# A change to a kernel

A Trainium2 kernel in Tile. Each change is traced through the code before it is run; then its result is given, and at the end why.

## The inputs

From the reference program:

~~~python
D_MODEL = 1024
BATCH = 1
SEQ = 512
DEPTH = 1
CTX_LEN = 256
GRID_W = 64
NORM_EPS = 1e-6
RW_HEAD = 64
RW_HEADS = D_MODEL // RW_HEAD
RW_DIM = RW_HEADS * RW_HEAD
RW_DECAY_LORA = 64
RW_AAA_LORA = 64
RW_GATE_LORA = 128
RW_GN_EPS = 64e-5
RW_COLS = 3 * RW_DIM + 2 * RW_DECAY_LORA + 2 * RW_AAA_LORA + RW_GATE_LORA
RW_SPLITS = (RW_DIM, 2 * RW_DIM, 3 * RW_DIM, 3 * RW_DIM + 2 * RW_DECAY_LORA, 3 * RW_DIM + 2 * RW_DECAY_LORA + 2 * RW_AAA_LORA)
SSM_DIM = 2 * D_MODEL
SSM_HEAD = 64
SSM_HEADS = SSM_DIM // SSM_HEAD
SSM_GROUPS = 4
SSM_HPG = SSM_HEADS // SSM_GROUPS
SSM_STATE = 128
SSM_CONV = 5
SSM_CHUNK = 128
SSM_BC = SSM_GROUPS * SSM_STATE
SSM_CONV_DIM = SSM_DIM + 2 * SSM_BC
SSM_COLS = SSM_DIM + SSM_CONV_DIM + 2 * SSM_HEADS
GATE_COLS = 2 * D_MODEL
N_IN = RW_COLS + SSM_COLS + GATE_COLS
IN_SPLITS = (RW_COLS, RW_COLS + SSM_COLS)
N_EXPERTS = 16
EXPERT_FF = 1024
EC_CAPACITY = 2
F32 = jnp.float32
kernel_name = 'hybrid_rwkv7_mamba2_ec_moe_dit_block'
~~~

The reference program's inputs, by name, type and shape:

~~~text
x: float32 [1, 512, 1024]
c: float32 [1, 1024]
ctx: float32 [1, 256, 1024]
c_ctx: float32 [1024]
ada_w: float32 [1, 1024, 6144]
ada_b: float32 [1, 6144]
norm1_pre: float32 [1, 1024]
norm1_post: float32 [1, 1024]
norm2_pre: float32 [1, 1024]
norm2_post: float32 [1, 1024]
w_in: float32 [1, 1024, 10688]
rw_mu: float32 [1, 2, 3456]
rw_w0: float32 [1, 2, 1024]
rw_w2: float32 [1, 2, 64, 1024]
rw_a0: float32 [1, 2, 1024]
rw_a2: float32 [1, 2, 64, 1024]
rw_g2: float32 [1, 128, 1024]
rw_kk: float32 [1, 1024]
rw_ka: float32 [1, 1024]
rw_rk: float32 [1, 16, 64]
rw_ln_w: float32 [1, 1024]
rw_ln_b: float32 [1, 1024]
ssm_conv_w: float32 [1, 3072, 5]
ssm_conv_b: float32 [1, 3072]
ssm_dt_bias: float32 [1, 2, 32]
ssm_a_log: float32 [1, 2, 32]
ssm_d: float32 [1, 32]
ssm_norm: float32 [1, 2048]
proj_a: float32 [1, 1024, 1024]
proj_b: float32 [1, 2048, 1024]
w_out: float32 [1, 1024, 1024]
router: float32 [1, 1024, 16]
exp_w1: float32 [1, 16, 1024, 1024]
exp_w3: float32 [1, 16, 1024, 1024]
exp_w2: float32 [1, 16, 1024, 1024]
~~~

## The kernel

This version passes the check below. Parts that the changes do not touch are left out, as marked.

~~~python
import itertools
import math
from contextlib import ExitStack
import concourse.bass as bass
import concourse.tile as tile
from concourse import mybir
F32 = mybir.dt.float32
F32R = mybir.dt.float32r
BF = mybir.dt.bfloat16
I32 = mybir.dt.int32
AF = mybir.ActivationFunctionType
OP = mybir.AluOpType
AX = mybir.AxisListType
# ... lines 14 to 16 left out
SEQ = 512
# ... lines 18 to 44 left out
ST = (0, 0, 2, 2, 2, 2, 2, 2, 1, 1, 0, 0, 0, 0, 0, 0)
# ... lines 46 to 78 left out
class Block:
    def __init__(self, tc, A, out):
        self.tc, self.nc, self.A, self.out = tc, tc.nc, A, out
    def consts(self, ctx):
# ... lines 83 to 85 left out
        self.ident = c.tile([128, 128], F32, name="ident")
# ... lines 87 to 97 left out
    def params(self, stage, ps, tag, g):
# ... lines 99 to 101 left out
        for name, ap in g:
# ... lines 103 to 105 left out
            where.append((name, r, n))
# ... lines 107 to 109 left out
        pt = ps.tile([128, 512], F32, name="pt", tag=tag, bufs=4)
        nc.tensor.transpose(pt[:, :r], stage[:r, :], self.ident[:r, :r])
# ... lines 112 to 128 left out
    def ada_rows(self, pool, psum, condT, g, m, tag, bufs):
        nc, A = self.nc, self.A
        ps = psum.tile([128, 512], F32, name="adaps", tag=tag, bufs=bufs)
        w = A["ada_w"][0]
        wt = []
        def load(kt):
            t = pool.tile([128, 2048], F32, name="adaw", tag="adaw", bufs=8 if g == 0 else 2)
            nc.sync.dma_start(t, w[kt * 128:(kt + 1) * 128, g * 2048:(g + 1) * 2048])
            wt.append(t)
# ... lines 138 to 142 left out
        for kt in range(KT):
            if kt + ahead < KT:
                load(kt + ahead)
            for q in range(4):
                nc.tensor.matmul(ps[32 * q:32 * q + m, :], condT[:, kt, :m], wt[kt][:, q * 512:(q + 1) * 512],
                                 start=(kt == 0), stop=(kt == KT - 1), skip_group_check=True, tile_position=(0, 32 * q))
# ... lines 149 to 152 left out
    def mod_T(self, psum, rows, tag, bufs):
        nc = self.nc
        pt = psum.tile([128, 4, 4, 32], F32, name="modT", tag=tag, bufs=bufs)
        for b in range(4):
            nc.tensor.transpose(pt[:, b].rearrange("p q r -> p (q r)"), rows[:, b * 128:(b + 1) * 128], self.ident)
        return pt
    def phase0(self, hl, hc):
# ... lines 160 to 165 left out
        with tc.tile_pool(name="p0", bufs=1) as p, tc.tile_pool(name="p0p", bufs=1, space=PSUM) as ps:
# ... lines 167 to 170 left out
            for name, src, nt in (("xl", A["x"], 4), ("xc", A["ctx"], 2)):
                for i in range(nt):
                    t = p.tile([128, D], F32, name=f"{name}{i}")
                    nc.scalar.dma_start(t, src[0, i * 128:(i + 1) * 128, :])
                    xn.append(t)
# ... lines 176 to 202 left out
            cut = slice(0, SEQ), slice(SEQ, TOK)
            for kt in range(KT):
                for r, t0, nt, _, _ in both:
                    pt = ps.tile([128, 512], F32, name="hT", tag="hT", bufs=4)
                    for i in range(nt):
                        nc.tensor.transpose(pt[:, i * 128:(i + 1) * 128], xn[t0 + i][:, kt * 128:(kt + 1) * 128], self.ident)
# ... lines 209 to 225 left out
            for kt in range(KT):
                for r, t0, nt, H, L in both:
# ... lines 228 to 230 left out
                    nc.scalar.activation(x, x, AF.Identity, bias=m[1], scale=m[0])
                    (nc.vector if r or kt % 4 == 3 else nc.gpsimd).tensor_sub(L[:, kt, :], x, H[:, kt, :].bitcast(F32))
                if kt == 4:
                    self.first.append(self.load_w(3200, 128))
    def late_params(self, pool, ps):
        A = self.A
        stage = pool.tile([128, 776], F32, name="stage", tag="t1", bufs=2)[:, :128]
        self.finish(self.params(stage, ps, "ra", [
            ("npre2", A["norm2_pre"]), ("w0", A["rw_w0"]), ("a0", A["rw_a0"]), ("kk", A["rw_kk"]), ("ka", A["rw_ka"]),
            ("rk", A["rw_rk"]), ("lnw", A["rw_ln_w"]), ("lnb", A["rw_ln_b"]), ("cb", A["ssm_conv_b"]), ("snorm", A["ssm_norm"])]))
# ... lines 241 to 264 left out
    def inproj_g(self, n, ctx, w):
# ... lines 266 to 269 left out
        for j, (w_, H) in enumerate(((hi, 0), (hi, 1), (lo, 0))):
# ... lines 271 to 279 left out
    def shift(self, dst, off, pl, pc, blk):
# ... lines 281 to 283 left out
        if pc is not None:
            parts.append((dst[:, 0:CTX], pc, CTX))
        for o, ps, n in parts:
# ... lines 287 to 289 left out
    def columns(self, t):
        t = t[:, 0:128].bitcast(I32)
        self.nc.gpsimd.iota(t, pattern=[[1, 128]], base=0, channel_multiplier=-1)
        return t
    def masks(self):
        nc, c = self.nc, self.c
        with self.tc.tile_pool(name="mk", bufs=1) as m:
            jp = self.columns(m.tile([128, 128], F32, name="jp"))
            nc.vector.tensor_scalar(self.ident, jp, 0.0, None, op0=OP.is_equal)
            si = m.tile([128, 128], I32, name="si")
# ... lines 300 to 302 left out
            nc.vector.tensor_copy(df, jp[:, 0:64])
# ... lines 304 to 307 left out
            nc.vector.tensor_scalar(mk[:, 0, 0], df, 0.0, None, op0=OP.is_gt)
            nc.vector.tensor_scalar(mk[:, 0, 1], df, 0.0, None, op0=OP.is_ge)
            nc.vector.tensor_scalar(mk[0:64, 1, 0], sf[0:64], 63.0, None, op0=OP.is_gt)
# ... lines 311 to 317 left out
    def setup1(self, pool, tp):
# ... lines 319 to 326 left out
        for i, n in enumerate(("w0", "a0")):
            nc.vector.tensor_scalar(self.wa[:, i], P[n][:, 0:16], 0.5, None, op0=OP.mult)
        nc.vector.memset(self.half, 0.5)
        self.pcs, self.PC = (self.const(192).rearrange("p (b d s) -> p b d s", d=2, s=12) for _ in range(2))
# ... lines 331 to 341 left out
    def zeros(self, pool):
        self.zb = pool.tile([128, 512], BF, name="zb")
        self.nc.vector.memset(self.zb, 0.0)
    def setup_conv(self, pool, tags):
        self.us, self.ctags = [], tags[1:]
        for i in range(2):
            u = pool.tile([128, 776], F32, name=f"u{i}", tag=tags[0], bufs=2)
            self.nc.gpsimd.memset(u, 0.0)
            self.us.append(u)
# ... lines 351 to 367 left out
    def low_in(self, pool, i, x, y):
        nc = self.nc
        H = [slice(0, 64), slice(64, 128)]
# ... lines 371 to 387 left out
    def conv(self, pool, b, w):
# ... lines 389 to 400 left out
        nc.scalar.activation(acc[:, s:s + n], u[:, s:s + n], AF.Identity, bias=P["cb"][:, b:b + 1], scale=cw[:, b, 0:1])
# ... lines 402 to 411 left out
    def zgate(self, pool, b, w, tag="zg", bufs=1):
        nc = self.nc
        z = b < 16
        pl, _ = yield from self.inproj_g(128, False, w)
# ... lines 416 to 425 left out
    def filler(self, pool, blocks):
# ... lines 427 to 442 left out
        for i, k in enumerate(blocks):
# ... lines 444 to 459 left out
    def rw_in(self, pool, z):
# ... lines 461 to 467 left out
        for j, (x, p) in enumerate(blocks):
# ... lines 469 to 471 left out
            else:
# ... lines 473 to 475 left out
                t.append(tile(TOK if x else SEQ, {8: "k", 16: "v", 0: "r"}[x]))
                self.shift(t[-1], CTX if x else 0, pl, pc, x + p)
                if x == 0:
                    self.kvr.append(t)
# ... lines 480 to 518 left out
        return ps.tile([128, SEQ], F32, name="ra", tag="ra"), ps.tile([128, CTX], F32, name="rac", tag="ra")
    def rw_head(self, pool, ps, p, f):
# ... lines 521 to 524 left out
        H = [slice(0, 64), slice(64, 128)]
        for i, n in enumerate(("rw_w2", "rw_a2")):
# ... lines 527 to 531 left out
        for d, h in enumerate(H):
# ... lines 533 to 537 left out
        for i0, n in ((0, 4), (4, 2)):
            pt = ps.tile([128, 4, 128], F32, name="pvt", tag="ra")
            for i in range(n):
                nc.tensor.transpose(pt[:, i], v[:, (i0 + i) * 128:(i0 + i + 1) * 128], self.ident)
# ... lines 542 to 554 left out
        nc.scalar.activation(rn, rn, AF.Ln)
        nc.scalar.activation(rn, rn, AF.Exp, scale=-0.5)
# ... lines 557 to 559 left out
    def rw_elem(self, pool, ps, p, d, f):
# ... lines 561 to 566 left out
        def low(i, bias):
            o = tile(TOK, "sa"[i], 1 + i)
            h = slice(64 * d, 64 * d + 64)
            pl, pc = self.two(ps)
            x = self.low[i, d]
            for q, c in ((pl, slice(CTX, TOK)), (pc, slice(0, CTX))):
# ... lines 573 to 575 left out
            nc.scalar.activation(o[:, CTX:], pl, AF.Tanh, bias=bias, scale=0.5)
            nc.scalar.activation(o[:, :CTX], pc, AF.Tanh, bias=bias, scale=0.5)
            if HE[i]:
                nc.scalar.activation(o, o, AF.Identity, bias=self.half, scale=0.5)
# ... lines 580 to 588 left out
        E = pool.tile([128, 12, 65], F32, name="E", tag="E", bufs=1)
        one, now, prev, end = ((slice(0, 1), slice(1, 65), slice(0, 64), 64) if d == 0 else
                               (slice(64, 65), slice(0, 64), slice(1, 65), 0))
        nc.gpsimd.memset(E[:, :, one], 1.0)
        nc.scalar.activation(E[:, :, now], ch(s), AF.Exp, scale=-C0)
        IE = tile(TOK, "IE")
        nc.scalar.activation(IE, s, AF.Exp, scale=C0)
        AR = self.tp.tile([128, 20, 64], F32, name="AR", tag="AR", bufs=2)
        if d == 0:
            nc.gpsimd.tensor_copy(self.pcs[:, p, d, :], E[:, :, end])
            nc.vector.tensor_mul(AR[:, 0:12], ch(nkk), E[:, :, prev])
            nc.vector.tensor_mul(AR[:, 12:20], ch(r), E[:, 4:12, now])
        else:
            nc.gpsimd.tensor_copy(self.pcs[:, p, d, 0:4], E[:, 3::-1, end])
            nc.gpsimd.tensor_copy(self.pcs[:, p, d, 4:12], E[:, 11:3:-1, end])
            nc.vector.tensor_mul(AR[:, 3::-1, ::-1], ch(nkk)[:, 0:4], E[:, 0:4, prev])
            nc.vector.tensor_mul(AR[:, 11:3:-1, ::-1], ch(nkk)[:, 4:12], E[:, 4:12, prev])
            nc.vector.tensor_mul(AR[:, 19:11:-1], ch(r), E[:, 4:12, now])
# ... lines 607 to 611 left out
        nc.scalar.activation(a, a, AF.Identity, scale=P["ka"][:, p:p + 1], bias=self.ka1[:, p:p + 1])
# ... lines 613 to 629 left out
    def rw_products(self, pool, ps, p, d, AR, BK, f, t2, last=False):
        nc = self.nc
        H = [slice(0, 64), slice(64, 128)]
# ... lines 633 to 639 left out
        Xs = [pool.tile([128, 20, 64], F32, name="X", tag="X", bufs=2) for _ in range(2)]
        for u0, m in ((0, 1), (4, 2), (8, 2)):
            pa = [ps.tile([128, 4, m, 64], F32, name="pab", tag="ra") for _ in range(2)]
# ... lines 643 to 650 left out
            for a, X in enumerate(Xs):
                o = X[:, 4:20].rearrange("p (x u) t -> p u x t", x=2)[:, u0 - 4:u0] if m > 1 else X[:, 0:4, None]
                nc.vector.tensor_mul(o, pa[a], self.mk[:, d, None, 0:m].to_broadcast([128, 4, m, 64]))
            f()
            f()
        for a, X in enumerate(Xs):
            xs = X.rearrange("q (g u) t -> q g (u t)", u=2)
            for b in range(2):
                q = 2 * d + b
                nc.sync.dma_start(self.d1[p % 3][:, 24 * q + 12 * a:24 * q + 12 * a + 12, :],
                                  X[32 * q:32 * q + 32, 0:12, 32 * b:32 * b + 32])
            nc.sync.dma_start(self.d3[p % 3][d, :, 12 * a:12 * a + 12], X[64 * d:64 * d + 32, 0:12, 32:64])
            nc.sync.dma_start(ALd[:, V[d], d, a].rearrange("g k t -> k g t"), xs[V[d], 0:6])
            nc.sync.dma_start(RBd[:, :, d, a].rearrange("g k t -> k g t"), xs[:, 6:10])
# ... lines 665 to 667 left out
        for g in range(3):
            pt = ps.tile([128, 4, 128], F32, name="pbt", tag="ra")
            for u in range(4):
                nc.tensor.transpose(pt[:, u], BK[:, chunk(4 * g + u)].rearrange("p x t -> p (x t)"), self.ident)
# ... lines 672 to 677 left out
    def tri(self, pool, p):
# ... lines 679 to 682 left out
        lo, hi = slice(0, 16), slice(16, 32)
        for i, (x, y) in enumerate(((lo, lo), (hi, hi), (lo, hi))):
            nc.sync.dma_start(Ad[:, i], d1[x, :, y].rearrange("s u t -> u s t"))
        prod = lambda n: pool.tile([96, 512], F32, name="pr", tag="pr", bufs=PRB)[:, :n]
        for s in range(14, -1, -1):
            n, r = 15 - s, slice(s + 1, 16)
            prv = prod(2 * n * n).rearrange("p (h c t) -> p h c t", h=2, t=n)
            nc.vector.tensor_mul(prv, T[:, :, r, r], Ad[:, 0:2, s, r][:, :, None, :].to_broadcast([96, 2, n, n]))
            nc.vector.reduce_sum(T[:, :, r, s], prv, axis=AX.X)
# ... lines 692 to 699 left out
        for c in range(0, 16, 2):
            n = c + 2
            prv = prod(32 * n).rearrange("p (c s t) -> p c s t", c=2, s=16)
            nc.vector.tensor_mul(prv, T[:, 1, c:c + 2, 0:n][:, :, None, :].to_broadcast([96, 2, 16, n]),
                                 Ad[:, 2, :, 0:n][:, None].to_broadcast([96, 2, 16, n]))
            nc.vector.reduce_sum(W[:, c:c + 2], prv, axis=AX.X)
            if c % 4:
                yield
        for s in range(0, 16, 2):
            n = 16 - s
            prv = prod(32 * n).rearrange("p (c s x) -> p c s x", c=16, s=2)
            nc.vector.tensor_mul(prv, W[:, :, s:16][:, :, None, :].to_broadcast([96, 16, 2, n]),
                                 U[:, s:s + 2, s:16][:, None].to_broadcast([96, 16, 2, n]))
            nc.vector.reduce_sum(Tf[:, 16:32, s:s + 2], prv, axis=AX.X)
# ... lines 714 to 718 left out
    def tri2(self, pool, ps, tag, p):
# ... lines 720 to 732 left out
        for _ in range(LAG if tag == "A" else 1):
            yield
        Xs = A21
        lo, hi = [[slice(64 * d + x, 64 * d + x + 32) for d in range(2)] for x in (0, 32)]
# ... lines 737 to 746 left out
        for u0 in (0, 12):
            px = ps.tile([128, 12, 32], F32, name="py", tag=tag)
# ... lines 749 to 768 left out
    def scan_load(self, t, p, g):
        nc = self.nc
        q = nc.scalar if p + g == 0 else nc.sync
        H = [slice(0, 64), slice(64, 128)]
# ... lines 773 to 792 left out
    def scan(self, pool, ps, p, side):
        nc = self.nc
        H = [slice(0, 64), slice(64, 128)]
# ... lines 796 to 798 left out
        mm = lambda o, w, x, f=True, l=True: nc.tensor.matmul(o, w, x, start=f, stop=l, skip_group_check=True)
# ... lines 800 to 802 left out
        for s in range(12):
# ... lines 804 to 810 left out
            if s == 3:
                for h in range(2):
                    y.append(ps.tile([128, 2, 256], F32, name=f"py{h}", tag="y", bufs=2))
                    mm(y[h].rearrange("p r t -> p (r t)"), self.zb[:, :128], self.zb)
# ... lines 815 to 827 left out
            if s < 11:
                pn = ctile()
                for d in range(2):
                    mm(pn[H[d]], self.ident[H[d], H[d]], SV[H[d], :, d, j], True, False)
# ... lines 832 to 843 left out
            if s < 11:
                for r, a, d in every:
                    mm(pn[H[d], r, a], BT[:, r, d, j, a], SV[:, r, d, j, a], False, True)
                for d in range(2):
                    o = SV[H[d], :, d, j + 1] if j < 1 else nxt[0][H[d], :, d, 0]
                    nc.vector.tensor_mul(o, pn[H[d]], self.PC[H[d], 2 * p:2 * p + 2, :, s:s + 1].to_broadcast([64, 2, 2, 64]))
# ... lines 850 to 852 left out
            for _ in range(SS if p == 0 else 1):
# ... lines 854 to 856 left out
    def rw_out(self, pool, ps, pp, py):
# ... lines 858 to 862 left out
        for h in range(2):
            nc.scalar.activation(ys[:, h], py[h], AF.Copy)
        yield
        for r in range(2):
            p, y = 2 * pp + r, ys[:, :, r]
            bon = tile("obon")
            nc.sync.dma_start(bon, self.bond[p])
            lg = pool.tile([128, 128], F32, name="lg", tag="lg", bufs=1)
            nc.sync.dma_start(lg, self.A["rw_g2"][0][:, p * 128:(p + 1) * 128])
            yield
            pm = psum()
            nc.tensor.matmul(half(pm), self.bones, y, start=True, stop=True)
            dv = tile("od")
            nc.vector.scalar_tensor_tensor(half(dv), half(pm), -1.0 / 64, y, op0=OP.mult, op1=OP.add)
            nc.scalar.activation(y, half(dv), AF.Square)
            yield
            pv = psum()
            nc.tensor.matmul(half(pv), self.bones, y, start=True, stop=True)
            sd = tile("osd")
            nc.scalar.activation(sd, pv, AF.Ln, bias=self.gneps, scale=1.0 / 64)
            nc.scalar.activation(sd, sd, AF.Exp, scale=-0.5)
            nc.vector.tensor_mul(dv, dv, sd)
            nc.scalar.activation(dv, dv, AF.Identity, bias=P["lnb"][:, p:p + 1], scale=P["lnw"][:, p:p + 1])
            nc.gpsimd.tensor_add(dv, dv, bon)
            yield
            pg = psum()
            nc.tensor.matmul(pg, lg, self.xg, start=True, stop=True)
            nc.vector.tensor_mul(dv, dv, pg)
            hl = pool.tile([128, 2, SEQ], F32R, name="ohl", tag="ohl", bufs=1)
            nc.scalar.activation(hl[:, 0], dv, AF.Copy)
            nc.vector.tensor_sub(hl[:, 1], dv, hl[:, 0].bitcast(F32))
            nc.gpsimd.dma_start(self.yad[p], hl.bitcast(F32))
# ... lines 895 to 910 stand in the diff
            nc.gpsimd.dma_start(self.dpar[64 * h:64 * h + 64, :],
                                bass.AP(tensor=A["ssm_d"].tensor, offset=A["ssm_d"].offset + h, ap=[[0, 64], [2, 16]]))
        self.CH = sp.tile([128, SEQ], F32R, name="CH")
        self.ecumT = sp.tile([128, 4, 64], F32, name="ecumT")
        self.dtT = sp.tile([128, 4, 64], F32, name="dtT")
        self.sfT = sp.tile([128, 6, 64], F32, name="sfT")
        self.dec = sp.tile([128, 4, 64], F32, name="dec")
        T = lambda n: p.tile([64, TOK], F32, name=n)
        x, u, w, s2, q = (T(f"dt{i}") for i in range(5))
        nc.sync.dma_start(x, self.dtd)
        prm = p.tile([64, 2], F32, name="dtprm")
        nc.sync.dma_start(prm[:, 0:1], A["ssm_dt_bias"][0].rearrange("d h -> (d h)")[:, None])
        nc.sync.dma_start(prm[:, 1:2], A["ssm_a_log"][0].rearrange("d h -> (d h)")[:, None])
        na = p.tile([64, 1], F32, name="dtna")
        nc.scalar.activation(na, prm[:, 1:2], AF.Exp)
        nc.vector.tensor_scalar(na, na, -1.0, None, op0=OP.mult)
        nc.vector.tensor_scalar(x, x, prm[:, 0:1], None, op0=OP.add)
        nc.scalar.activation(u, x, AF.Abs)
        nc.scalar.activation(u, u, AF.Exp, scale=-1.0)
        nc.vector.tensor_scalar(w, u, 2.0, None, op0=OP.add)
        nc.vector.reciprocal(w, w)
        nc.vector.tensor_mul(u, u, w)
        nc.vector.tensor_mul(s2, u, u)
        nc.vector.tensor_scalar(q, s2, 2.0 / 17, 2.0 / 15, op0=OP.mult, op1=OP.add)
        for k in (13, 11, 9, 7, 5, 3, 1):
            nc.vector.tensor_mul(q, q, s2)
            nc.vector.tensor_scalar(q, q, 2.0 / k, None, op0=OP.add)
        nc.vector.tensor_mul(q, q, u)
        dt = q
# ... lines 940 to 946 left out
        hf, hb = slice(0, 32), slice(32, 64)
        L, C = slice(CTX, TOK), slice(0, CTX)
        def scan(o, h, t, back):
            r = slice(None, None, -1) if back else slice(None)
            nc.vector.tensor_tensor_scan(o[h, t][:, r], m128[h, t], da[h, t][:, r], 0.0, OP.mult, OP.add)
        scan(cum, hf, L, False)
        scan(cum, hb, L, True)
        scan(opp, hf, L, True)
        scan(opp, hb, L, False)
        scan(opp, hf, C, True)
        scan(opp, hb, C, False)
        nc.vector.tensor_sub(opp, opp, da)
        nc.scalar.activation(opp, opp, AF.Exp)
        nc.vector.tensor_mul(opp, opp, dt)
        nc.vector.tensor_copy(self.CH[0:64], cum[:, L])
        nc.vector.tensor_sub(self.CH[64:128], cum[:, L], self.CH[0:64].bitcast(F32))
        end = p.tile([64, 4], F32, name="dtend")
        cc = cum[:, L].rearrange("p (c t) -> p c t", t=128)
        nc.vector.tensor_copy(end[hf], cc[hf, :, 127])
        nc.vector.tensor_copy(end[hb], cc[hb, :, 0])
        yield
        tile = lambda n: ps.tile([128, n, 64], F32, name="dtp", tag="A", bufs=1)
        pt = tile(4)
        for c in range(4):
            nc.tensor.transpose(pt[:, c], cum[:, CTX + 128 * c:CTX + 128 * c + 128], self.ident[0:64, 0:64])
        nc.scalar.activation(self.ecumT, pt, AF.Exp)
        nc.vector.tensor_scalar(self.ncumT, pt, -1.0, None, op0=OP.mult)
        yield
        pt = tile(4)
# ... lines 976 to 981 stand in the diff
            nc.tensor.transpose(pt[:, c], opp[:, 128 * c:128 * c + 128], self.ident[0:64, 0:64])
        nc.vector.tensor_copy(self.sfT, pt)
        yield
        pt = tile(4)
        for c in range(4):
            nc.tensor.matmul(pt[:, c], end[:, c:c + 1].to_broadcast([64, 128]), self.ident[0:64, 0:64], start=True, stop=True)
        nc.scalar.activation(self.dec, pt, AF.Exp)
    hd = staticmethod(lambda t: t.rearrange("p (e v) -> p e v", v=64))
    def per_head(self, t, i, d, g):
        return t[:, i, d * 32 + 8 * g:d * 32 + 8 * g + 8][:, :, None].to_broadcast([128, 8, 64])
    def ssd_prep(self, pool, ps, g):
        nc, hd = self.nc, self.hd
        any_ps = lambda: ps.tile([128, 512], F32, name="sps", tag="sps", bufs=2)
        Bc = pool.tile([128, TOK], F32, name="Bc", tag="Bc", bufs=1)
        nc.sync.dma_start(Bc, self.xd[16 + g])
        Cc = pool.tile([128, SEQ], F32, name="Cc", tag="Cc", bufs=1)
        nc.sync.dma_start(Cc, self.xd[20 + g][:, CTX:])
        xc = pool.tile([128, 4, TOK], F32, name="xc", tag="xc", bufs=1)
        for b in range(4):
            nc.sync.dma_start(xc[:, b], self.xd[4 * g + b])
        xt = pool.tile([128, 6, 512], F32, name="xt", tag="xt", bufs=2)
        Bt = pool.tile([128, 6, 128], F32, name="Bt", tag="Bt", bufs=1)
# ... lines 1004 to 1009 stand in the diff
            for i in range(n):
                nc.tensor.transpose(pt[:, i * 128:i * 128 + 128], Bc[:, (i0 + i) * 128:(i0 + i) * 128 + 128], self.ident)
            nc.scalar.activation(Bt[:, i0:i0 + n].rearrange("p i n -> p (i n)"), pt[:, :n * 128], AF.Copy)
            yield 512 * n
        for i in range(6):
            pt = any_ps()
            for b in range(4):
                nc.tensor.transpose(pt[:, b * 128:b * 128 + 128], xc[:, b, i * 128:i * 128 + 128], self.ident)
            nc.scalar.activation(xt[:, i], pt, AF.Copy)
            yield 2048
        pt = any_ps()
        for c in range(4):
# ... lines 1022 to 1027 stand in the diff
            hs = pool.tile([128, 4, 512], F32, name="hs", tag="hs", bufs=1)
            xss = []
            scaled = lambda i: self.ssd_scaled(pool, xt, i, d, g)
            xss = [scaled(0), scaled(1)]
            pt = any_ps()
            for i in range(2):
                nc.tensor.matmul(pt, Bt[:, i], xss[i], start=i == 0, stop=i == 1)
                xss.append(scaled(2 + cs[i]))
                yield 2048
            nc.scalar.activation(hs[:, cs[0]], pt, AF.Copy)
            for k in range(3):
                c, cn = cs[k], cs[k + 1]
                pt = any_ps()
                nc.tensor.matmul(pt, Bt[:, 2 + c], xss[2 + k], start=True, stop=True)
                if k == 0:
                    xss.append(scaled(2 + cs[2]))
                nc.gpsimd.tensor_mul(hd(hs[:, cn]), hd(hs[:, c]), self.per_head(self.dec, c, d, g))
                nc.vector.tensor_add(hs[:, cn], hs[:, cn], pt)
                yield 2048
            for k in range(4):
                c = cs[k]
                pt = any_ps()
                nc.tensor.matmul(pt, Cc[:, c * 128:c * 128 + 128], hs[:, c], start=True, stop=True)
                if d == 0:
                    nc.vector.tensor_mul(hd(yi[:, c]), hd(pt), self.per_head(self.ecumT, c, d, g))
                else:
# ... lines 1054 to 1059 stand in the diff
        self.nc.vector.tensor_mul(self.hd(xs), self.hd(xt[:, i]), self.per_head(self.sfT, i, d, g))
        return xs
# ... lines 1062 to 1113 stand in the diff
        while gen is not None and cols > 0:
            n = next(gen, None)
            if n is None:
                return
            cols -= n
            self.feed(n * self.mix)
    def ssd_out(self, pool, B, py, z, xk):
        nc, P = self.nc, self.P
        y = pool.tile([128, SEQ], F32, name="y2", tag="y2", bufs=2)
        nc.vector.scalar_tensor_tensor(y, xk, self.dpar[:, B:B + 1], py.rearrange("p c t -> p (c t)"), op0=OP.mult, op1=OP.add)
        nc.gpsimd.tensor_mul(y, y, z)
        if B == 0:
            nc.scalar.activation(self.sqs, y, AF.Square)
        else:
            sq = pool.tile([128, SEQ], F32, name="y2s", tag="y2s", bufs=1)
            nc.scalar.activation(sq, y, AF.Square)
            nc.gpsimd.tensor_add(self.sqs, self.sqs, sq)
        w = pool.tile([128, SEQ], F32, name="y2w", tag="y2w", bufs=1)
        nc.vector.tensor_scalar(w.rearrange("p (r c) -> p c r", r=ROWS), y.rearrange("p (c r) -> p c r", r=ROWS),
                                P["snorm"][:, B:B + 1], None, op0=OP.mult)
        hl = pool.tile([128, 2, SEQ], F32R, name="yhl", tag="yhl", bufs=1)
        nc.scalar.activation(hl[:, 0], w, AF.Copy)
        nc.vector.tensor_sub(hl[:, 1], w, hl[:, 0].bitcast(F32))
        nc.sync.dma_start(self.ybd[B], hl.bitcast(F32))
    def ssd_norm(self, pool, ps):
        nc = self.nc
        self.rsb = self.sqs
        tile = lambda: ps.tile([128, 512], F32, name="pss", tag="sps", bufs=2)
        pss = tile()
# ... lines 1143 to 1148 left out
        for i in range(4):
            nc.tensor.matmul(pss[:, i * 128:i * 128 + 128], rs[:, i:i + 1].to_broadcast([128, 128]), self.ident, start=True, stop=True)
        nc.vector.tensor_copy(self.rsb.rearrange("p (r c) -> p c r", r=ROWS), pss.rearrange("p (c r) -> p c r", r=ROWS))
    def load_ya(self, pool):
        ya = []
        for tag, n, bufs in (("xc", 3, 1), ("hs", 2, 1), ("xt", 3, 2)):
# ... lines 1155 to 1160 left out
    def project_a(self, ob, g, w):
# ... lines 1162 to 1164 left out
        for j, (x, h) in enumerate(((0, 0), (0, 1), (1, 0))):
# ... lines 1166 to 1170 left out
    def merge(self, hl, pool, ps):
# ... lines 1172 to 1190 left out
        wo = [hl.tile([128, KT, 512], F32R, name=f"wo{i}", tag=t) for i, t in enumerate(("hlH", "hlL"))]
        self.wo = [wo, self.wq]
        Wo = A["w_out"][0].rearrange("(k p) n -> p k n", p=128)
        def load_o(j):
            h, k = divmod(j, 4)
            ks = slice(2 * k, 2 * k + 2)
# ... lines 1197 to 1237 left out
    def merge_out(self, hl, pool, ps):
# ... lines 1239 to 1243 left out
        xn = [tile(D, "xn", 2) for _ in range(2)]
        H = [slice(0, 512), slice(512, 1024)]
        def project(i, ks, hs=(0, 1)):
            mH, mL = (self.mHL[:, i, j] for j in range(2))
            if po[i] is None:
                po[i] = [ps.tile([128, 512], F32, name="wo", tag="mp", bufs=5) for _ in range(2)]
# ... lines 1250 to 1256 left out
        def squares(xs):
            ss = tile(2, "oss", 4)
            for h in range(2):
                nc.scalar.activation(xn[1][:, 0:512], xs[h], AF.Square, accum_out=ss[:, h:h + 1])
            return ss
        def rsqrt2(dst, ss):
            v, y = tile(1, "rv", 2), tile(1, "ry", 2)
            nc.vector.tensor_scalar(ss[:, 0:1], ss[:, 0:1], ss[:, 1:2], 1.0 / D, op0=OP.add, op1=OP.mult)
            nc.scalar.activation(y, ss[:, 0:1], AF.Sqrt, bias=self.eps)
# ... lines 1266 to 1271 left out
        def residual(i):
            ss = squares(po[i])
            pg[i] = [tile(512, "pg", 2) for _ in range(2)]
# ... lines 1275 to 1283 left out
        def turn(i, s=iter(())):
            hT[i] = pool.tile([128, KT, 128], F32, name="hT2", tag="hT2", bufs=2)
            for h in range(2):
                p = ps.tile([128, 4, 128], F32, name="xT", tag="xT", bufs=2)
                for q in range(4):
                    nc.tensor.transpose(p[:, q], self.x1[:, i, h * 512 + q * 128:h * 512 + q * 128 + 128], self.ident)
# ... lines 1290 to 1331 left out
        for k in range(KT):
            nc.tensor.matmul(pl[:, 4], self.mod2[:, 1, k:k + 1].to_broadcast([128, 128]), rt[:, 1, k], start=k == 0, stop=k == KT - 1)
# ... lines 1334 to 1348 left out
        nc.scalar.activation(m[:, 4:5], self.eps, AF.Exp)
        b = lambda t: t[:, :, None].to_broadcast([128, 4, 16])
        nc.vector.reduce_max(m[:, 0:4], aff, axis=AX.X)
        nc.vector.tensor_sub(aff, aff, b(m[:, 0:4]))
        nc.scalar.activation(aff, aff, AF.Exp)
        nc.vector.reduce_sum(m[:, 4:8], aff, axis=AX.X)
# ... lines 1355 to 1358 left out
        for i in range(4):
            if i > 1:
                xn.append(tile(D, "xn", 2))
# ... lines 1362 to 1364 left out
    def warm(self, ps, tag, bufs, n):
        if n:
            t = ps.tile([128, 512], F32, name="warm", tag=tag, bufs=bufs)
            for _ in range(n):
                self.nc.tensor.matmul(t[:, 0:128], self.ident, self.ident, start=True, stop=True)
    def ada_late(self, pool, gi):
# ... lines 1371 to 1381 left out
        for q in range(2):
            pr = slice(32 * (gq + q), 32 * (gq + q) + 1)
            cs = slice(q * 512, q * 512 + 512)
            e = [pool.tile([128, 512], F32, name="aext", tag="aext", bufs=2) for _ in range(2)]
            nc.sync.dma_start(e[0][pr, :512], A["ada_b"][:, gc + q * 512:gc + q * 512 + 512])
            nc.sync.dma_start(e[1][pr, :512], A[post][:, cs])
            nc.vector.tensor_add(e[0][pr, :512], e[0][pr, :512], rows[pr])
            nc.vector.tensor_mul(e[0][pr, :512], e[0][pr, :512], e[1][pr, :512])
            nc.sync.dma_start(self.Gd[gi:gi + 1, cs], e[0][pr, :512])
        if gi == 1:
            nc.vector.scalar_tensor_tensor(self.mod2[:, 0], self.mod2[:, 0], 1.0, P["npre2"], op0=OP.add, op1=OP.mult)
    def w_src(self, i):
        e, j = divmod(i, 12)
        q = j // 2
        name, ks, fs = "exp_w2", slice(2 * j - 16, 2 * j - 14), slice(0, D)
        if j < 8:
            name, ks = ("exp_w1", "exp_w3")[j % 2], slice(2 * q, 2 * q + 2)
            if e == 15:
                ks, fs = slice(4 * (q % 2), 4 * (q % 2) + 4), slice(512 * (q // 2), 512 * (q // 2) + 512)
# ... lines 1401 to 1406 left out
    def w_load(self, i, ts, pin=False):
# ... lines 1408 to 1413 left out
        for j, t in enumerate(ts):
            pin(self.nc.sync.dma_start(t.rearrange("p a (b f) -> p (a b) f", b=k // 2), src[:, n * j:n * j + n]))
        return [ts[0][:, 0], ts[-1][:, ts[-1].shape[1] - 1]]
    def route_in(self, rp, pool):
# ... lines 1418 to 1424 left out
        nc.vector.scalar_tensor_tensor(self.rt[:, 0], self.rt[:, 1], -.5, self.mod2[:, 0, :, None].to_broadcast([128, KT, 16]),
                                       op0=OP.mult, op1=OP.mult)
        self.G1 = pool.tile([128, D], F32, name="G1", tag="G1")
        nc.sync.dma_start(self.G1, self.Gd[0:1, :].to_broadcast([128, D]))
        for i in range(4):
            nc.sync.dma_start(self.x1[:, i], A["x"][0, i * 128:i * 128 + 128, :])
    def route(self, pool, op, ps):
        nc = self.nc
        pa = ps.tile([16, SEQ], F32, name="paf", tag="paf", bufs=1)
        for i in range(4):
            nc.tensor.transpose(pa[:, i * 128:i * 128 + 128], self.aff[:, i], self.ident)
# ... lines 1436 to 1438 left out
        upto, all_, sel = (t[:, 0, 128 * j:128 * j + 64].bitcast(BF) for j in range(3))
        sel = sel[:, 0:64].rearrange("p (i e) -> p i e", e=16)
        nc.vector.tensor_scalar(upto, self.columns(t[:, 1, 256:384]), 0.0, None, op0=OP.is_ge)
# ... lines 1442 to 1446 left out
        pt = ps.tile([128, 4, 16], F32, name="pps", tag="plg", bufs=1)
        for i in range(4):
            nc.tensor.transpose(pt[:, i], w[8][:, i * 128:i * 128 + 128], self.ident[0:16, 0:16])
        nc.vector.tensor_scalar(sel, pt, 0.0, None, op0=OP.is_lt)
        pp = ps.tile([128, 4, 16], F32, name="pos", tag="paf", bufs=1)
        for i in range(4):
            for j in range(i + 1):
                nc.tensor.matmul(pp[:, i], upto if j == i else all_, sel[:, j], start=j == 0, stop=j == i)
        rt = self.rp.tile([128, 2, KT, 16], F32R, name="rt2", tag="rt").rearrange("p j k e -> p (j k e)")
        posT = rt[:, 0:64].rearrange("p (i e) -> p i e", e=16)
        nc.vector.tensor_mul(posT, pp, sel)
# ... lines 1458 to 1465 left out
    def one_hot(self, o, e):
        n = list(o.shape)
        self.nc.vector.tensor_tensor(o, e[..., None].to_broadcast(n), self.slot[:, None, None, :].to_broadcast(n), op=OP.is_equal)
    def gather(self, ps, tags, h):
# ... lines 1470 to 1478 left out
        for kt in range(KT):
# ... lines 1480 to 1484 left out
            nc.scalar.activation(self.xe[h][:, kt].rearrange("p e s -> p (e s)"), pt, AF.Identity,
                                 bias=self.mod2[:, 1, kt:kt + 1], scale=self.mod2[:, 0, kt:kt + 1])
            yield
    def experts(self, slots, hl, rp, pool, ps):
# ... lines 1489 to 1507 left out
        ph, hid, hd, yf, O, Y, OH = {}, {}, {}, {}, {}, {}, {}
        def front(e, g=iter(()), fill=iter(()), steps=8 * (1,)):
            ph[e] = [ps.tile([128, 512], F32, name="ph", tag="ph", bufs=2) for _ in range(2)]
            for k in range(4):
                w1, w3 = take(12 * e + 2 * k), take(12 * e + 2 * k + 1)
                for j in range(2):
                    next(g, None)
                    kt = 2 * k + j
                    x = self.xe[e // 4][:, kt, e % 4]
                    for f in range(2):
                        fs = slice(512 * f, 512 * f + 512)
                        nc.tensor.matmul(ph[e][f][0:64], x, w1[j][:, fs], start=kt == 0, stop=kt == 7, skip_group_check=True)
                        nc.tensor.matmul(ph[e][f][64:128], x, w3[j][:, fs], start=kt == 0, stop=kt == 7, skip_group_check=True)
                    for _ in range(steps[kt]):
                        next(fill, None)
            self.finish(fill)
            hid[e] = [hx[:, f] for f in range(2)]
            for f in range(2):
                nc.scalar.activation(hid[e][f], ph[e][f], AF.Copy)
        def front_last(fill, steps):
            e = 15
            ph[e] = [ps.tile([128, 512], F32, name="ph", tag="ph", bufs=2) for _ in range(2)]
            hid[e] = []
            for f in range(2):
                for q in range(2):
# ... lines 1533 to 1536 left out
                    for j in range(4):
                        kt = 4 * q + j
                        x, cs = self.xe[3][:, kt, 3], slice(512 * (j % 2), 512 * (j % 2) + 512)
                        nc.tensor.matmul(ph[e][f][0:64], x, w1[j // 2][:, cs], start=kt == 0, stop=kt == 7, skip_group_check=True)
                        nc.tensor.matmul(ph[e][f][64:128], x, w3[j // 2][:, cs], start=kt == 0, stop=kt == 7, skip_group_check=True)
                        for _ in range(steps[8 * f + kt]):
# ... lines 1543 to 1546 left out
                hid[e].append(hx[:, f])
                nc.scalar.activation(hid[e][f], ph[e][f], AF.Copy)
            for _ in fill:
                pass
            py = back(e)
            next(py)
# ... lines 1553 to 1555 left out
            next(py)
            gates(e)
            return self.finish(py)
        def twice(e):
            if e not in OH:
                o2 = OH[e] = self.op.tile([128, 4, 2, 64], F32R, name="o2", tag="o2", bufs=1)
                self.one_hot(o2, self.posT[:, :, e:e + 1].to_broadcast([128, 4, 2]))
            return OH.pop(e).rearrange("p i a s -> p i (a s)")
        def by_slot(e, o2):
            po = ps.tile([128, 512], F32, name="poh", tag="pt", bufs=2)
            for i in range(4):
                nc.tensor.transpose(po[:, i * 128:i * 128 + 128], o2[:, i].bitcast(F32), self.ident)
            O[e] = self.ys[:, 4 + e % 4]
            nc.scalar.activation(O[e], po, AF.Copy)
        def hidden(e, f):
            if not f:
                hd[e] = hx[:, 2].rearrange("p (k s) -> p k s", s=64)
            pt = ps.tile([128, 4, 128], F32, name="pht", tag="pt", bufs=2)
            for b in range(4):
                nc.tensor.transpose(pt[:, b], hid[e][f][:, b * 128:b * 128 + 128], self.ident)
# ... lines 1576 to 1578 left out
            nc.vector.tensor_mul(hd[e][:, 4 * f:4 * f + 4], sg, pt[:, :, 64:128])
        def gates(e):
# ... lines 1581 to 1584 left out
            nc.vector.reduce_sum(self.gate[:, e:e + 1], pg, axis=AX.X)
            if 3 < e < 15:
                by_slot(e, o2)
        def back(e):
            py = ps.tile([128, 512], F32, name="pye", tag="py", bufs=2)
            for k in range(4):
                w2 = take(12 * e + 8 + k)
                for j in range(2):
                    kt = 2 * k + j
                    for c in range(2):
                        nc.tensor.matmul(py[64 * c:64 * c + 64], hd[e][:, kt], w2[j][:, 512 * c:512 * c + 512],
                                         start=kt == 0, stop=kt == 7, skip_group_check=True)
                yield
            if e == 15:
                return py
            yf[e] = yfs.rearrange("p a (b f) -> p (a b) f", b=2)[:, e % 4]
            nc.scalar.activation(yf[e], py, AF.Copy, scale=self.gate[:, e:e + 1])
            if e > 6:
                split(e)
        def split(e):
            Y[e] = [self.ys[:, 2 * (e % 2) + h] for h in range(2)]
            for h, y in enumerate(Y[e]):
                own, other = slice(64 * h, 64 * h + 64), slice(64 - 64 * h, 128 - 64 * h)
                nc.scalar.activation(y[own], yf[e][own], AF.Copy)
                nc.vector.tensor_sub(y[other], yf[e][own], y[own].bitcast(F32))
        def scatter(grp):
            for i in range(4):
                for h in range(2):
                    pc = ps.tile([128, 512], F32, name="psc", tag="psc", bufs=2)
                    for k, e in enumerate(grp):
# ... lines 1615 to 1621 left out
        def tokens(dst, src, o2):
            pt = ps.tile([128, 512], F32, name="tok", tag="py", bufs=2)
            for i in range(4):
                for h in range(2):
                    nc.tensor.matmul(pt[64 * h:64 * h + 64], o2[:, i, 64 * h:64 * h + 64].bitcast(F32), src[:, i, 512 * h:512 * h + 512],
                                     start=i == 0, stop=i == 3, skip_group_check=True)
# ... lines 1628 to 1635 left out
        def inv_rms(dst, src):
            n = src.shape[1]
            y, v, w = (fin2[:, 1, 140 + 4 * j:140 + 4 * j + n] for j in range(3))
            nc.scalar.activation(y, src, AF.Sqrt, scale=1.0 / D, bias=self.eps)
# ... lines 1640 to 1655 left out
        def rows(r):
            for i in r:
                for c in range(2):
                    cs = slice(512 * c, 512 * c + 512)
                    a = self.acc[:, i, cs]
                    nc.vector.scalar_tensor_tensor(a, a, fin2[:, 1, 172 + i:173 + i], G[:, cs], op0=OP.mult, op1=OP.mult)
                    (nc.gpsimd if c or i < 3 else nc.vector).tensor_add(a, a, self.x1[:, i, cs])
# ... lines 1663 to 1666 left out
        for e in range(16):
# ... lines 1668 to 1678 left out
            elif e == 13:
                fin = self.op.tile([128, 4, 512], F32, name="fin", tag="xe0")
                fin2 = self.op.tile([128, 4, 512], F32, name="fin", tag="xe1")
                idx = fin2[:, 1, 176:177].bitcast(I32)
                G = fin2[:, 2:4].rearrange("p a f -> p (a f)")
                nc.gpsimd.dma_start(G, self.Gd[1:2, :].to_broadcast([128, D]))
                Gh, pairs, row, half = fin[:, 0], fin2[:, 1, 0:128], fin2[:, 1, 128:132], fin2[:, 1, 132:133]
                for h in range(2):
                    nc.gpsimd.dma_start(Gh[64 * h:64 * h + 64], self.Gd[1:2, 512 * h:512 * h + 512].to_broadcast([64, 512]))
                for h in range(2):
                    nc.vector.tensor_add(pairs[:, 64 * h:64 * h + 64], self.ident[:, 0:64], self.ident[:, 64:128])
# ... lines 1690 to 1696 left out
            elif e == 15:
# ... lines 1698 to 1701 left out
                with self.tc.manual_schedule(engines=set(ML)):
                    py = front_last(fill, ST)
                break
            front(e, g, fill, steps)
            for f in range(3):
                for _ in range(GB[f]):
# ... lines 1708 to 1720 left out
            self.finish(back(e))
        (x, a, y), g = (fin[:, i] for i in (1, 2, 3)), fin2[:, 0]
        ss, rs = fin2[:, 1, 133:134], fin2[:, 1, 134:135]
        nc.vector.scalar_tensor_tensor(y, py, self.gate[:, 15:16], a, op0=OP.mult, op1=OP.add)
# ... lines 1725 to 1730 left out
        nc.gpsimd.indirect_dma_start(out=self.out.rearrange("b s (h d) -> (b s h) d", h=2),
                                     out_offset=bass.IndirectOffsetOnAxis(ap=idx[:, :1], axis=0), in_=y, in_offset=None)
def body(tc, A, out):
    with ExitStack() as ctx:
# ... lines 1735 to 1757 left out
        pl = lambda n, **k: tc.tile_pool(name=n, bufs=1, reuse_waits="tile", **k)
# ... lines 1759 to 1762 left out
        with ExitStack() as hx:
            hcx = hx.enter_context(ExitStack())
            hc = hcx.enter_context(pl("hc"))
            E = mybir.EngineType
            with tc.manual_schedule(engines={E.PE, E.Activation, E.SP}):
# ... lines 1768 to 1785 left out
            with pl("ip", space=PSUM) as B.ip, pl("sc") as sc, pl("scp", space=PSUM) as scp, ExitStack() as scx:
# ... lines 1787 to 1791 left out
                with tc.manual_schedule(engines={mybir.EngineType.PE}):
                    for p in range(4):
                        py = B.scan(sc, scp, p, side)
                        if p == 0:
                            for _ in side:
# ... lines 1797 to 1800 left out
                            sp = hx.enter_context(pl("ssdc", side="right"))
                            sc2 = scx.enter_context(pl("sc2"))
                            B.late = itertools.chain(B.ada_late(sc2, 0), B.ada_late(sc2, 1))
                        side = B.rw_out(sc2, scp, p, py)
                        next(side)
                        if p == 1:
                            setup = B.ssd_setup(sp, sc2, scp)
# ... lines 1808 to 1813 left out
                    for _ in range(8):
# ... lines 1815 to 1821 left out
            B.zeros(sp)
# ... lines 1823 to 1846 left out
        with pl("mg") as mg:
# ... lines 1848 to 1856 left out
            with pl("mg2") as m2, pl("mgo", space=PSUM) as mp:
# ... lines 1858 to 1860 left out
                B.early += [B.w_load(2 + ER + i, [t], True) for i, t in enumerate((B.once[:, 0], B.once[:, 1], B.cst, B.hx))]
# ... lines 1862 to 1889 left out
~~~

## The check

Each version is built for the chip and then run in the instruction-level simulator with its race detector on. The run must end, and the outputs must be finite and agree with the reference within bounds. A version can fail by a data race, a semaphore race, a deadlock, NaN or inf, wrong values, a read of memory that it has not written, or a refusal by the build. The simulator fills memory that was never written with NaN and refuses most reads of bytes that still belong to an earlier tile. Tile gives a tile its slot at its first write; tiles of one tag take their slots in the order in which the code first writes them, while other ready work may be reordered; a deadlock over slots is found when the kernel is built. The race detector takes semaphore waits and drains, with what follows from them, as order. Queue order serves between TensorE's matmuls and transposes, except in the row-tile case below; on another engine it does not order a compute instruction's write after an earlier compute instruction's read, whatever the distance. It also counts as data races, when nothing orders them, two engines on one PSUM bank and 32-partition quadrant, reads included; two matmuls from different row tiles of one tiling mode into one bank and quadrant; and two Pool instructions in which different Q7 cores both read or both write the same 16 partitions, the cores being counted from each operand's start partition. A wait on an engine's compute instruction covers its earlier compute instructions. Most reads of SBUF or PSUM bytes last written under another tensor's name are refused, padding included.

## Change 1, to the kernel above

~~~diff
--- before.py
+++ after.py
@@ -895,16 +895,13 @@
     def ssd_setup(self, sp, p, ps):
         nc, A = self.nc, self.A
         self.sp = sp
-        self.identR = sp.tile([128, 128], F32R, name="identR")
-        nc.vector.tensor_copy(self.identR, self.ident)
         sel = self.sel = sp.tile([128, 64], F32R, name="sel")
         nc.vector.tensor_add(sel, self.ident[:, 0:64], self.ident[:, 64:128])
-        self.neg = sp.tile([128, 2, 4, 128], F32R, name="neg")
+        self.fore = sp.tile([128, 4, 128], I32, name="fore")
         self.ncumT = sp.tile([128, 4, 64], F32, name="ncumT")
         jp = self.columns(self.ncumT.rearrange("p c h -> p (c h)"))
-        for d, op in ((0, OP.is_lt), (1, OP.is_gt)):
-            for c in range(4):
-                nc.vector.tensor_scalar(self.neg[:, d, c], jp, 0.0, -30000.0, op0=op, op1=OP.mult)
+        for c in range(4):
+            nc.vector.tensor_scalar(self.fore[:, c], jp, 0.0, None, op0=OP.is_ge)
         nc.vector.memset(self.ones, 1.0)
         self.dpar = sp.tile([128, 16], F32, name="dpar")
         for h in range(2):
@@ -976,6 +973,10 @@
         for c in range(4):
             nc.tensor.transpose(pt[:, c], dt[:, CTX + 128 * c:CTX + 128 * c + 128], self.ident[0:64, 0:64])
         nc.vector.tensor_copy(self.dtT, pt)
+        ln = self.sfT[:, 0:4]
+        nc.vector.tensor_scalar(ln, self.dtT, 1e-37, None, op0=OP.max)
+        nc.scalar.activation(ln, ln, AF.Ln)
+        nc.vector.tensor_add(self.ncumT, self.ncumT, ln)
         yield
         pt = tile(6)
         for c in range(6):
@@ -1004,6 +1005,7 @@
         cb = pool.tile([128, 512], F32, name="cb", tag="cb", bufs=2)
         yi = pool.tile([128, 4, 512], F32, name="yi", tag="yi", bufs=2)
         self.sg[g] = xt, cb, yi
+        cd = pool.tile([128, 4, 9], F32, name="cd", tag="cd", bufs=1)
         yield 0
         for i0, n in ((0, 4), (4, 2)):
             pt = any_ps()
@@ -1022,6 +1024,10 @@
             nc.tensor.matmul(pt[:, c * 128:c * 128 + 128], Bc[:, CTX + c * 128:CTX + c * 128 + 128], Cc[:, c * 128:c * 128 + 128],
                              start=True, stop=True)
         nc.scalar.activation(cb, pt, AF.Copy)
+        t = pool.tile([128, 512], F32, name="xs", tag="xs", bufs=3).rearrange("p (c t) -> p c t", c=4)
+        nc.vector.tensor_mul(t, pt.rearrange("p (c t) -> p c t", c=4), self.ident[:, None].to_broadcast([128, 4, 128]))
+        nc.vector.reduce_sum(cd[:, :, 8], t, axis=AX.X)
+        nc.vector.tensor_mul(cd[:, :, 0:8], cd[:, :, 8:9].to_broadcast([128, 4, 8]), self.dtT[:, :, 32 + 8 * g:40 + 8 * g])
         yield 2048
         for d in range(2):
             cs = [0, 1, 2, 3] if d == 0 else [3, 2, 1, 0]
@@ -1054,6 +1060,9 @@
                     t = pool.tile([128, 512], F32, name="xs", tag="xs", bufs=3)
                     nc.vector.tensor_mul(hd(t), hd(pt), self.per_head(self.ecumT, c, d, g))
                     nc.gpsimd.tensor_add(yi[:, c], yi[:, c], t)
+                    t = pool.tile([128, 512], F32, name="xs", tag="xs", bufs=3)
+                    nc.gpsimd.tensor_mul(hd(t), hd(xt[:, 2 + c]), cd[:, c, 0:8, None].to_broadcast([128, 8, 64]))
+                    nc.gpsimd.tensor_add(yi[:, c], yi[:, c], t)
                 yield 2048
     def ssd_scaled(self, pool, xt, i, d, g):
         xs = pool.tile([128, 512], F32, name="xs", tag="xs", bufs=3)
@@ -1062,52 +1071,47 @@
     def ssd_main(self, pool, ps, g, prep):
         nc, P = self.nc, self.P
         xt, cb, yi = self.sg[g]
-        units = [(b, d) for b in range(4) for d in range(2)]
-        py, ms, tl = {}, {}, {}
-        def front(b, d):
-            if d == 0:
+        units = [(b, i) for b in range(4) for i in range(2)]
+        ms, tl = {}, {}
+        def front(b, i):
+            if i == 0:
                 z = tl[b] = [pool.tile([128, SEQ], F32, name=n, tag=n, bufs=2) for n in ("zt", "xk")]
                 nc.sync.dma_start(z[0], self.zd[4 * g + b])
                 nc.sync.dma_start(z[1], self.xd[4 * g + b][:, CTX:])
-                xdt = tl[b, 0] = []
-                for e in (2 * b, 2 * b + 1):
-                    t = pool.tile([128, 2, 4, 64], F32, name="xdt", tag="xdt", bufs=4)
-                    r = self.dtT.rearrange("p c (d h) -> p d c h", d=2)[:, :, :, 8 * g + e:8 * g + e + 1]
-                    for dd in range(2):
-                        nc.gpsimd.tensor_mul(t[:, dd], xt[:, 2:6, e * 64:e * 64 + 64], r[:, dd].to_broadcast([128, 4, 64]))
-                    xdt.append(t)
-            m = ms[b, d] = []
-            for e in (2 * b, 2 * b + 1):
-                r = d * 32 + 8 * g + e
+            E = []
+            for d in range(2):
+                r = d * 32 + 8 * g + 2 * b + i
                 pt = ps.tile([128, 512], F32, name="sel", tag="sel", bufs=2)
-                nc.tensor.matmul(pt, self.sel[:, r:r + 1].to_broadcast([128, 128]), self.CH, start=True, stop=False)
-                nc.tensor.matmul(pt, self.identR, self.neg[:, d].rearrange("p c t -> p (c t)"), start=False, stop=True)
-                M = pool.tile([128, 4, 128], F32, name="M", tag="M", bufs=4)
+                nc.tensor.matmul(pt, self.sel[:, r:r + 1].to_broadcast([128, 128]), self.CH, start=True, stop=True)
+                o = pool.tile([128, 512], F32, name="Eb", tag="Eb", bufs=2) if d else pt
                 for c in range(4):
-                    nc.scalar.activation(M[:, c], pt[:, c * 128:c * 128 + 128], AF.Exp, bias=self.ncumT[:, c, r:r + 1])
-                nc.vector.tensor_mul(M.rearrange("p c t -> p (c t)"), M.rearrange("p c t -> p (c t)"), cb)
-                m.append(M)
-        def back(b, d):
-            if d == 0:
-                t = py[b] = ps.tile([128, 4, 128], F32, name="sy", tag="sy", bufs=2)
-                nc.tensor.matmul(t.rearrange("p c t -> p (c t)"), self.zb[:, :128], self.zb, start=True, stop=True,
+                    cs = slice(c * 128, c * 128 + 128)
+                    nc.scalar.activation(o[:, cs], pt[:, cs], AF.Exp, bias=self.ncumT[:, c, r:r + 1])
+                E.append(o)
+            M = ms[b, i] = pool.tile([128, 4, 128], F32, name="M", tag="M", bufs=4)
+            nc.vector.copy_predicated(E[1], self.fore.rearrange("p c t -> p (c t)"), E[0])
+            nc.vector.tensor_mul(M.rearrange("p c t -> p (c t)"), E[1], cb)
+        def back(b):
+            py = ps.tile([128, 4, 128], F32, name="sy", tag="sy", bufs=2)
+            nc.tensor.matmul(py.rearrange("p c t -> p (c t)"), self.zb[:, :128], self.zb, start=True, stop=True,
+                             skip_group_check=True)
+            for c in range(4):
+                nc.tensor.matmul(py[:, c], yi[:, c, b * 128:b * 128 + 128], self.ident, start=False, stop=False,
                                  skip_group_check=True)
-                for c in range(4):
-                    nc.tensor.matmul(t[:, c], yi[:, c, b * 128:b * 128 + 128], self.ident, start=False, stop=False,
-                                     skip_group_check=True)
             for c in range(4):
                 for i in range(2):
-                    nc.tensor.matmul(py[b][64 * i:64 * i + 64, c], tl[b, 0][i][:, d, c], ms[b, d][i][:, c], start=False,
+                    h = 128 * b + 64 * i
+                    nc.tensor.matmul(py[64 * i:64 * i + 64, c], xt[:, 2 + c, h:h + 64], ms[b, i][:, c], start=False,
                                      stop=False, skip_group_check=True)
-            if d == 1:
-                self.ssd_out(pool, 4 * g + b, py[b], *tl[b])
+            self.ssd_out(pool, 4 * g + b, py, *tl[b])
         front(*units[0])
-        for i, u in enumerate(units):
-            if i + 1 < len(units):
-                front(*units[i + 1])
+        for n, (b, i) in enumerate(units):
+            if n + 1 < len(units):
+                front(*units[n + 1])
             self.weave(prep, self.prepc)
             self.feed(self.hop)
-            back(*u)
+            if i:
+                back(b)
         if prep is not None:
             self.weave(prep, 1 << 30)
     def weave(self, gen, cols):
~~~

### Trace

1. The diff, hunk by hunk.
 - `ssd_setup`: drops `identR` and F32R `neg` [128,2,4,128]; adds I32 `fore` [128,4,128], four `is_ge` writes from `jp`.
 - dt block: `ln` is a view of `self.sfT[:, 0:4]`; max, Ln, then an add into `ncumT`.
 - `ssd_prep`: `cd` [128,4,9], tag "cd", bufs=1; an "xs" scratch, a product with `ident`, a reduce, a product with `dtT`; in d=1 an "xs" tile and two Pool ops into `yi`.
 - `ssd_main`: units become (b, i); one select matmul per direction; Exp in place in PSUM for d=0, into SBUF "Eb" (bufs=2) for d=1; `copy_predicated`; one M per head; `back(b)` once per block, using `xt` in place of "xdt".

2. Algebra of the mask. `columns` gives free index minus partition, so `jp` = t − s. Old `neg` killed t<s for d=0 and t>s for d=1, so both directions kept t=s. `fore` is 1 for t≥s, so `copy_predicated` puts the forward value there and leaves the backward value for t<s. The backward diagonal is therefore lost from M. Is it restored? `cd[:, :, 8]` sums `pt` times the identity over t, giving C·B at s=t on partition s; `cd[:, :, 0:8]` multiplies by `self.dtT[:, :, 32 + 8 * g:40 + 8 * g]`, the backward heads. The d=1 loop adds `xt[:, 2 + c]` times that to `yi[:, c]` for c=3,2,1,0. The exponent there is 0, so the missing term is exactly this one.

3. dt is no longer multiplied into x. Is it elsewhere? The bias is now −cum[s] + ln dt[s], so Exp gives exp(cum[t]−cum[s])·dt[s], with s the partition, as a per-partition bias requires. `ecumT` comes from `pt`, not from `ncumT`, and the state path uses `opp` times `dt`, so dt is not counted twice. The clamp at 1e-37 keeps Ln finite.

4. Who owns `sfT` bytes when `ln` uses them? The max writes `sfT[:, 0:4]` before Ln reads it, under the same tile. The later `nc.vector.tensor_copy(self.sfT, pt)` overwrites all six chunks after the add, an order Tile keeps as a dependency. `jp` aliases `ncumT`, and its reads by `fore` precede the write of −cum. No unwritten byte is read.

5. Shapes in `ssd_prep`. `t` is [128,4,128], the reduce over X yields [128,4], matching `cd[:, :, 8]`. `cd[:, :, 8:9]` broadcasts to [128,4,8]. In the loop `cd[:, c, 0:8, None]` broadcasts to [128,8,64], matching `hd(t)`. The two new Pool ops take SBUF operands only. The PSUM product has one PSUM input, legal on VectorE; its bank is also read by the ScalarE copy to `cb`, and Tile serialises two engines on one bank.

6. Slots of "xs", bufs=3. The diagonal scratch is written and reduced before the first `scaled(0)`. In d=1 each trip uses two tiles, each consumed by a Pool add before a third successor is needed; the five `xss` tiles have been read by matmuls written earlier in the code. No cycle. `cd` is one tile per g, last read at c=0 of d=1, before the next prep writes it.

7. `front`, first trip (0,0): r = 8g and 32+8g. The "sel" tiles take both slots. For d=0 four activations read and write `pt[:, cs]` in place, fp32, one engine, disjoint 512-byte columns; four-byte writes to PSUM are legal for ScalarE. Next trip's second select matmul waits for `copy_predicated` to release E[0], which depends only on earlier work. `start=True` clears the bits, so ScalarE's values are overwritten. "Eb" uses one slot per unit.

8. Is `copy_predicated(E[1], fore, E[0])` legal? The destination and the int32 mask are SBUF, the data is the only PSUM input, all [128,512] from partition 0. The multiply by `cb` then reads E[1] on the same engine; the Trainium skill says the pipeline drain does not make that read safe, but Tile emits a semaphore for it.

9. `back`, middle trip b=1 after `front(2,0)`: live M tiles are (1,0), (1,1), (2,0), three of four. The stationary operand is `xt[:, 2 + c, h:h + 64]` with h = 128b+64i = 64·head, the slice `xdt` used. The zero matmul starts the bank, then `yi`, then both halves accumulate. All K=128, so no second row tile arises. Last trip (3,1) has no front, then back(3). `tl[b]` still holds two tiles for `ssd_out`.

10. `xt` now lives until `back`. Prep of g+1 takes the other of two slots, and g+2 first writes after main g is written. `load_ya` reuses tag "xt"; its call site is left out, so nothing is concluded from it. Space: 512+4096 bytes become 2048 in ssdc; "xdt" 8 KiB leaves, "Eb" 4 KiB and a small "cd" arrive. Other uses of `identR` or `neg` could only be in lines left out; none is printed.

11. Removing −30000 exposes the discarded halves. For t<s, cum_f[t]−cum_f[s] is positive, up to 127 steps of |da|. Above about 88 the Exp gives +inf in `pt`, and the t>s side of d=1 can do the same in Eb. Does that reach M? `copy_predicated` replaces every t≥s element of Eb, and never copies t<s from E[0], so inf is dropped by selection rather than multiplied by zero. Outputs stay finite. Whether an intermediate inf itself trips the check depends on input ranges and on that check; neither `a_log` and `dt_bias` values nor such a rule is printed. It stays an open risk.

12. Weighing. No certain fault in ordering, shapes, legality, slots or algebra was found. The riskiest new access is the unmasked Exp into PSUM, and `nc.vector.copy_predicated(E[1], ..., E[0])` is the line that keeps its possible inf out of M. The forecast is a pass, with an intermediate inf as the main alternative.

Verdict before the run: it passes the check (chance of passing: 62 in 100).

### Result

The version produced NaN or inf.

~~~text
NonfiniteError: dt.float32@sel_11827_set:[[512, 128], [1, 128]]_acted has 2 nonfinite elements, 0.01220703125%
~~~

## Trying a fix

Step 11 found it: the message's `sel` tile is `pt`, and `[[512, 128], [1, 128]]` is one `pt[:, cs]` chunk that the in-place d=0 Exp wrote. Two of its 16384 elements, 0.01220703125%, overflowed. The d=1 Exp needs the same bound.

~~~diff
--- before.py
+++ after.py
@@ -1087,5 +1087,6 @@
                 for c in range(4):
                     cs = slice(c * 128, c * 128 + 128)
-                    nc.scalar.activation(o[:, cs], pt[:, cs], AF.Exp, bias=self.ncumT[:, c, r:r + 1])
+                    nc.vector.tensor_scalar(pt[:, cs], pt[:, cs], self.ncumT[:, c, r:r + 1], 80.0, op0=OP.add, op1=OP.min)
+                    nc.scalar.activation(o[:, cs], pt[:, cs], AF.Exp)
                 E.append(o)
             M = ms[b, i] = pool.tile([128, 4, 128], F32, name="M", tag="M", bufs=4)
~~~

The argument is now complete before the cap, so every Exp result stays near 5.5e34 or below and is finite in both directions. Kept elements have a decay exponent of at most zero plus ln dt, far under 80, so they do not change. No tile or slot is added. Each chunk gains a VectorE access to the bank that Tile orders before the Exp. What remains is an unseen fault in `copy_predicated` or in the values. Chance of passing: 83 in 100.

The patched version passed the check.

The run confirms that bounding the argument before Exp passes the check; the patched version was not run on a chip. The patch removes the overflow and keeps the change. By the code the infinite values never reached `M`, so the patch leaves the outputs as they were: it satisfies the check and mends no wrong result. It gives up the bias folded into the activation, for eight more VectorE instructions per `front`, each in a PSUM bank that TensorE and ScalarE also use. The message showed only the d=0 tile, so the need at d=1 rests on the code, untested alone.

## Why change 1 failed

The rule that decides is in the check: "NaN or inf" stands in its list of failures without a limit to outputs, and the message shows that an intermediate tile counts. Before the change the `self.neg` matmul added −30000 to the growing half before its Exp. On a chip, by the code, the infinite values lie where `copy_predicated` does not copy from `E[0]`, or in elements of Eb that it replaces, and never reach `M`; only the checker objects (not run).

The trace in hindsight. Step 11 had the mechanism and set it aside, because no rule about intermediate values was printed. But the printed check lists "NaN or inf" as a failure of its own, beside the demand that the outputs be finite. Following inf to `M` answered whether the output suffers, not whether the version passes.

Step 11 also left ln dt[s] out of the exponent, although step 3 had put it in the bias. The input magnitudes are indeed not printed, so overflow was likely rather than certain. The removed `self.neg[:, d]` matmul, which had suppressed the growing half before Exp, should still have made NaN or inf the forecast.

Step 12 repeats the error by ranking a pass first because `copy_predicated` keeps inf out of `M`. The pass of the patched version, which leaves slots, shapes and the selection as they were, bears out the recounts of steps 5 to 10 as far as the check reaches.

To carry over. When a change moves a mask from before an Exp to a selection after it, work out the exponent on the discarded half. If intermediates are checked for finiteness, an overflow there fails even though no output takes the value.
